# A change to a kernel

A Trainium2 kernel in Tile. Each change is traced through the code before it is run; then its result is given, and at the end why.

## The inputs

From the reference program:

~~~python
D_MODEL = 1024
BATCH = 1
SEQ = 128
DEPTH = 2
DEC_BATCH = 1
DEC_SEQ = 256
PAST_LEN = 128
GRID_W = 64
ATT_HEADS = 8
ATT_KV_HEADS = 2
ATT_GROUP = ATT_HEADS // ATT_KV_HEADS
HEAD_DIM = 64
WINDOW = 128
ATT_BLOCK = 128
ROPE_BASE = 10000.0
GLA_HEADS = 4
GLA_DK = 64
GLA_DV = 128
GLA_RANK = 16
GLA_TAU = 16.0
GLA_CHUNK = 64
POOL_GROUPS = 4
POOL_GROUP_DIM = 128
POOL_WINDOWS = (2, 4, 8, 16)
D_FF = -(-8 * D_MODEL // (3 * 256)) * 256
ATT_Q = ATT_HEADS * HEAD_DIM
ATT_KV = ATT_KV_HEADS * HEAD_DIM
GLA_QK = GLA_HEADS * GLA_DK
GLA_VW = GLA_HEADS * GLA_DV
POOL_W = POOL_GROUPS * POOL_GROUP_DIM
IN_SPLITS = (ATT_Q, ATT_KV, ATT_KV, GLA_QK, GLA_QK, GLA_VW, GLA_VW, GLA_RANK, GLA_RANK, POOL_W, D_MODEL, D_MODEL, D_MODEL)
IN_WIDTH = sum(IN_SPLITS)
EPS = 1e-6
NEG = -1e30
kernel_name = 'hybrid_dit_prefix_ctx_step'
_drawn_inputs = setup_inputs
def setup_inputs(seed: int = 0) -> dict:
    key = jax.random.key(seed)
    ks = jax.random.split(key, 32)
    f32 = jnp.float32
    nrm = lambda k, shape, s: jax.random.normal(k, shape, f32) * s
    gain = lambda k, shape: 1.0 + 0.02 * jax.random.normal(k, shape, f32)
    D = D_MODEL
    return {
        'x_prompt': nrm(ks[0], (BATCH, SEQ, D), 1.0),
        'x_sample': nrm(ks[1], (DEC_BATCH, DEC_SEQ, D), 1.0),
        'c': nrm(ks[2], (DEC_BATCH, D), 1.0),
        'cache_k': nrm(ks[3], (DEC_BATCH, DEPTH, PAST_LEN, ATT_KV_HEADS, HEAD_DIM), 1.0),
        'cache_v': nrm(ks[4], (DEC_BATCH, DEPTH, PAST_LEN, ATT_KV_HEADS, HEAD_DIM), 1.0),
        'state_gla': nrm(ks[5], (DEC_BATCH, DEPTH, 2, GLA_HEADS, GLA_DK, GLA_DV), 1.0),
        'c_ctx': nrm(ks[6], (D,), 1.0),
        'w_in': nrm(ks[7], (DEPTH, D, IN_WIDTH), D ** -0.5),
        'g_qn': gain(ks[8], (DEPTH, HEAD_DIM)),
        'g_kn': gain(ks[9], (DEPTH, HEAD_DIM)),
        'att_sink': nrm(ks[10], (DEPTH, ATT_HEADS), 0.5),
        'w_gate2': nrm(ks[11], (DEPTH, 2, GLA_RANK, GLA_QK), GLA_RANK ** -0.5),
        'b_gate2': nrm(ks[12], (DEPTH, 2, GLA_QK), 0.1),
        'g_gla_out': gain(ks[13], (DEPTH, GLA_DV)),
        'w_pool': nrm(ks[14], (DEPTH, POOL_GROUPS, POOL_GROUP_DIM, POOL_GROUP_DIM), POOL_GROUP_DIM ** -0.5),
        'pool_scale': 1.0 + 0.1 * jax.random.normal(ks[15], (DEPTH, POOL_W), f32),
        'w_br_a': nrm(ks[16], (DEPTH, ATT_Q, D), ATT_Q ** -0.5),
        'w_br_b': nrm(ks[17], (DEPTH, GLA_VW, D), GLA_VW ** -0.5),
        'w_br_c': nrm(ks[18], (DEPTH, POOL_W, D), POOL_W ** -0.5),
        'w_out': nrm(ks[19], (DEPTH, D, D), D ** -0.5),
        'g_norm1': gain(ks[20], (DEPTH, D)),
        'g_norm2': gain(ks[21], (DEPTH, D)),
        'w_mod': nrm(ks[22], (DEPTH, D, 6 * D), D ** -0.5),
        'b_mod': nrm(ks[23], (DEPTH, 6 * D), 0.02),
        'w_ff_gate': nrm(ks[24], (DEPTH, D, D_FF), D ** -0.5),
        'w_ff_up': nrm(ks[25], (DEPTH, D, D_FF), D ** -0.5),
        'w_ff_down': nrm(ks[26], (DEPTH, D_FF, D), D_FF ** -0.5),
    }
def setup_inputs(seed=0):
    import zlib
    import numpy as np
    out = dict(_drawn_inputs(seed))
    spreads = {}
    factors = {'state_gla': 4.734,
     'g_qn': 24.329,
     'att_sink': 64.0,
     'g_gla_out': 7.114,
     'g_norm1': 2.952,
     'g_norm2': 2.8}
    for name, (base, spread) in spreads.items():
        noise = np.random.default_rng([zlib.crc32(name.encode()), seed]).standard_normal(out[name].shape)
        drawn = base * np.exp(spread * noise) if base else spread * noise
        out[name] = __import__('jax').numpy.asarray(drawn.astype(out[name].dtype))
    for name, factor in factors.items():
        out[name] = (out[name] * factor).astype(out[name].dtype)
    return out
~~~

## The kernel

This version passes the check below. Parts that the changes do not touch are left out, as marked.

~~~python
from contextlib import ExitStack
import concourse.bass as bass
import concourse.tile as tile
from concourse import mybir
from concourse._compat import with_exitstack
F32 = mybir.dt.float32
F32R = mybir.dt.float32r
U8 = mybir.dt.uint8
AF = mybir.ActivationFunctionType
ALU = mybir.AluOpType
AX = mybir.AxisListType
D = 1024
KT = D // 128
TC = 128
T = 384
HW = 25 * 128
NF = 22
L = 2
EPS = 1e-6
GLA_DV = 128
LEVELS = (128, 64, 32, 16, 8, 4, 2)
SEG = ((0, 128), (128, 384))
C_KA, C_VA, C_QB, C_KB, C_VB, C_RB, C_GL, C_UC = 512, 640, 768, 1024, 1280, 1792, 2304, 2336
C_GA, C_GB, C_GC = 2848, 3872, 4896
V_BMOD, V_N1, V_N2, V_PS, V_GLA, V_QN, V_KN, V_BG, NV = 0, 48, 56, 64, 68, 69, 70, 71, 75
class Kern:
    def __init__(self, ctx, tc, a, o):
        self.tc, self.nc, self.a, self.o = tc, tc.nc, a, o
        pool = lambda n, b, **k: ctx.enter_context(tc.tile_pool(name=n, bufs=b, **k))
        self.sb = pool("sb", 1)
        self.ps = pool("ps", 1, space=bass.MemoryType.PSUM)
        self.units = []
        self.segs = []
        self.threads = []
        self.wt = {}
        self.raw = {}
        self.n_split = 0
        self.n_raw = 0
        self.n_held = 0
# ... lines 40 to 45 stand in the diff
        self.accq = []
        self.htmp = {}
        self.pool_sub = set()
        self.low = []
        self.pend = set()
        self.late = []
        self.mark = 0
        self.modT = {}
        self.modfin = {}
        self.vec = {}
        self.nctr = 0
        self.sa_i = 0
        self.held = []
    def nm(self, s):
        self.nctr += 1
        return f"{s}_{self.nctr}"
    def t(self, tag, shape, dt=F32, bufs=1):
        return self.sb.tile(shape, dt, tag=tag, name=self.nm(tag), bufs=bufs)
    def mid(self, i, shape, dt=F32):
        return self.t(f"m{i}", shape, dt)
    def ev(self):
        return self.t("ev", [128, T], bufs=4)
    def p(self, tag, shape=(128, 512), bufs=1):
        return self.ps.tile(list(shape), F32, tag=tag, name=self.nm(tag), bufs=bufs)
    def pd(self):
        return self.p("d", bufs=3)
    def psa(self, hold=False):
        while self.sa_i % 4 in self.held:
            self.sa_i += 1
        i = self.sa_i % 4
        self.sa_i += 1
        if hold:
            self.held.append(i)
        return self.p(f"s{i}")
    def psg(self):
        return self.psa(), self.psa()
    def unit(self, key, dma, split=1024, mid=None):
        self.units.append((key, dma, split, mid))
        self.ringpos.append(None if mid is not None else self.n_ring)
        self.n_ring += mid is None
        return len(self.units) - 1
    def seg(self, units, fn, ticks=1):
        self.segs.append((units, fn, ticks))
    def run_low(self):
        low, self.low = self.low, []
        for f in low:
            f()
        self.pend.clear()
    def room(self, r):
        m = self.units[r][3]
        if m is not None:
            return m not in self.mid_used or self.mid_used[m] in self.freed
        p = self.ringpos[r] - self.RAWB
        return p < 0 or self.ringpos.index(p) in self.freed
    def pump(self):
        nc = self.nc
        self.run_low()
        while True:
            moved = False
            r = self.n_raw
            if r < len(self.units) and self.room(r):
                m = self.units[r][3]
                if m is None:
                    w = self.t("raw", [128, 1024], bufs=self.RAWB)
                else:
                    w = self.t(m if isinstance(m, str) else f"m{m}", [128, 1024])
                    self.mid_used[m] = r
                self.raw[r] = w
                self.units[r][1](w)
                self.n_raw += 1
                moved = True
            s = self.n_split
            if s < min(self.n_raw, self.split_lim):
                n = self.units[s][2]
                if not n:
                    self.n_split += 1
                    moved = True
                elif self.n_held < (self.HB):
                    f = slice(0, n)
                    w = self.raw.pop(s)
# ... lines 126 to 140 left out
    def run(self):
        for units, fn, ticks in self.segs:
# ... lines 143 to 146 left out
            for u in units:
                if self.wt.pop(u, None):
                    self.n_held -= 1
                else:
                    self.raw.pop(u)
# ... lines 152 to 159 left out
    def tick(self, n=1):
        for _ in range(n):
# ... lines 162 to 173 left out
    def join(self, gen):
        self.flush()
        for _ in gen:
# ... lines 177 to 179 left out
    def mm3(self, ps, u, nk, xs, k0, first, last, col=0, width=128):
# ... lines 181 to 184 left out
        for w, xi in ((h, 0), (h, 1), (l, 0)):
            for k in range(nk):
                nc.tensor.matmul(ps, w[:, k * width + col:k * width + col + 128], xs[xi](k0 + k),
# ... lines 188 to 192 left out
    def mm_side(self, pss, us, xs, after=None, lag=1):
# ... lines 194 to 285 left out
    def plan_start(self, rows, row_fn):
# ... lines 287 to 318 left out
        def post(n):
            raw = st.pop(n)
# ... lines 321 to 334 left out
        for s in range(KT + 2):
            if s < KT:
                for v in range(2):
                    self.seg([um[s][v]], lambda u, s=s, v=v: mod(u, s, v), 0)
            self.seg([], lambda s=s: copy(s), 0)
            if s == 0:
                self.seg([], bcast, 0)
            if 1 <= s <= KT:
                self.seg([], lambda s=s: post(s - 1), 0)
            if s == 1:
                self.seg([], self.x_rest, 0)
            if s == 4:
                self.seg([], lambda: self.load_gl(0), 0)
            if s == 4:
                self.seg([], lambda: self.prep_vec(0, 1), 0)
            if s == 6:
                self.seg([], self.started_fn, 0)
            if s >= 2:
                self.seg([ur[s - 2]], lambda u, s=s: row_fn(u, s - 2))
    def setup(self):
# ... lines 355 to 357 left out
        self.dmask = t("dmask", [128, 32])
        nc.sync.dma_start(self.dmask, a["dmask"])
        self.amask = t("amask", [128, 2, 128])
        nc.sync.dma_start(self.amask, a["amask"])
        self.sink = t("sink", [128, L, 8])
        for l in range(L):
            nc.sync.dma_start(self.sink[:, l], a["att_sink"][l:l + 1].to_broadcast([128, 8]))
        for _ in range(8):
            yield
        self.masks = t("masks", [128, 5, 32], U8)
        nc.vector.tensor_copy(self.masks.rearrange("p a b -> p (a b)"), mf[:, 0:160])
        self.nsink = t("nsink", [128, L, 8])
        nc.vector.tensor_scalar(self.nsink, self.sink, -1.0, None, op0=ALU.mult)
    def more_vec(self, l):
        self.load_vec(l)
        for _ in range(8):
            yield
        for part in range(2):
            self.prep_vec(l, part)
    def prep_vec(self, l, part):
        nc = self.nc
        c0, c1 = ((0, V_N2), (V_N2, NV))[part]
        ps = self.psa()
        nc.tensor.transpose(ps[:, 0:c1 - c0], self.vraw[l, part], self.ident[0:c1 - c0, 0:c1 - c0])
        if part == 0:
            self.vec[l] = self.t(f"vec{l}", [128, NV])
        v = self.vec[l]
        nc.vector.tensor_copy(v[:, c0:c1], ps[:, 0:c1 - c0])
        if part:
            nc.vector.tensor_scalar(v[:, V_QN:V_QN + 1], v[:, V_QN:V_QN + 1], 0.125, None, op0=ALU.mult)
            nc.vector.tensor_scalar(v[:, V_GLA:V_GLA + 1], v[:, V_GLA:V_GLA + 1], 0.5, None, op0=ALU.mult)
    def load_vec(self, l):
        nc, a = self.nc, self.a
        rows = lambda x: x.rearrange("(k p) -> k p", p=128)
        v = self.vraw[l, 0] = self.t("pr", [V_N2, 128], bufs=4)
        nc.sync.dma_start(v[V_BMOD:V_BMOD + 48], rows(a["b_mod"][l]))
        nc.sync.dma_start(v[V_N1:V_N1 + 8], rows(a["g_norm1"][l]))
        v = self.vraw[l, 1] = self.t("pr", [NV - V_N2, 128], bufs=4)
        at = lambda i, n=1: v[i - V_N2:i - V_N2 + n]
        q = nc.gpsimd
        q.dma_start(at(V_N2, 8), rows(a["g_norm2"][l]))
        q.dma_start(at(V_PS, 4), rows(a["pool_scale"][l]))
        q.dma_start(at(V_GLA), a["g_gla_out"][l:l + 1])
        q.dma_start(at(V_BG, 4), a["b_gate2"][l].rearrange("d (h p) -> (d h) p", p=128))
        for i in range(2):
            q.dma_start(at(V_QN)[:, i * 64:i * 64 + 64], a["g_qn"][l:l + 1])
            q.dma_start(at(V_KN)[:, i * 64:i * 64 + 64], a["g_kn"][l:l + 1])
    def mod_vec(self, l, v):
        st = {}
        def step(kt, mid):
            def fn(u):
                nc = self.nc
                if kt == 0:
                    st["ps"] = self.p("m")[:, 0:256]
                for j in range(4):
                    nc.tensor.matmul(st["ps"][32 * j:32 * j + 32], self.sc[:, kt, :],
                                     self.raw[u][:, j * 256:j * 256 + 256],
                                     start=kt == 0, stop=kt == KT - 1, tile_position=(0, 32 * j))
                if kt == KT - 1:
                    self.modfin[l, v] = self.spawn(self.mod_fin(l, v, st["ps"]))
            return [self.mod_unit(l, v, kt, mid)], fn, 0
        return [lambda mid, kt=kt: step(kt, mid) for kt in range(KT)]
    def mod_unit(self, l, v, kt, mid=None):
        return self.unit(("mod", l, v, kt), lambda tl: self.nc.sync.dma_start(
            tl, self.a["w_mod"][l][kt * 128:kt * 128 + 128, v * D:v * D + D]), 0, mid)
    def mod_vec_acc(self, l, v):
        st = {}
        def step(kt):
            def fn(u):
                nc = self.nc
                if kt == 0:
                    st["acc"] = [self.t(n, [128, 1024]) for n in ("P", "A")]
                for c, acc in enumerate(st["acc"]):
                    s = self.sc[:, kt, c:c + 1]
                    if kt == 0:
                        nc.vector.tensor_scalar(acc, self.raw[u], s, None, op0=ALU.mult)
                    else:
                        nc.vector.scalar_tensor_tensor(out=acc, in0=self.raw[u], scalar=s, in1=acc,
                                                       op0=ALU.mult, op1=ALU.add)
                if kt == KT - 1:
                    self.modfin[l, v] = self.spawn(fin())
            return [self.mod_unit(l, v, kt)], fn, 0
        def fin():
            for _ in range(5):
                yield
            ps = self.psa()
            for c, acc in enumerate(st["acc"]):
                for j in range(4):
                    self.nc.tensor.matmul(ps[32 * j:32 * j + 32, 0:256], self.pick[:, 32 * c:32 * c + 32],
                                          acc[:, j * 256:j * 256 + 256], start=c == 0, stop=c == 1,
                                          tile_position=(0, 32 * j))
# ... lines 449 to 456 stand in the diff
        nc.scalar.activation(raw, ps[:, 0:256], AF.Copy)
        for _ in range(6):
            yield
        while l not in self.vec:
            yield
        pt = self.psa()
        for b in range(2):
            nc.tensor.transpose(pt[:, b * 128:b * 128 + 128], raw[:, b * 128:b * 128 + 128], self.ident)
        m = self.modT[l]
        p4 = pt[:, 0:256].rearrange("p (b j v) -> p j b v", b=2, j=4)
        dst = m[:, v * 8:v * 8 + 8, :].rearrange("p (j b) v -> p j b v", j=4)
        src = pt[:, 0:256].rearrange("p (b j v) -> p j b v", b=2, j=4)[:, :, :, 0:2]
        bm = self.vec[l][:, V_BMOD + v * 8:V_BMOD + v * 8 + 8].rearrange("p (j b) -> p j b", j=4)
        nc.vector.tensor_tensor(dst, p4[:, :, :, 0:2], bm.unsqueeze(3).to_broadcast([128, 4, 2, 2]), op=ALU.add)
        if v == 1:
            self.scale1(l, 8, V_N1)
        elif v == 4:
            self.scale1(l, 32, V_N2)
        elif v in (2, 5):
            nc.vector.tensor_scalar(m[:, v * 8:v * 8 + 8], m[:, v * 8:v * 8 + 8], 0.5, None, op0=ALU.mult)
    def scale1(self, l, f, vg):
        m = self.modT[l]
        self.nc.vector.scalar_tensor_tensor(
            out=m[:, f:f + 8], in0=m[:, f:f + 8], scalar=1.0,
            in1=self.vec[l][:, vg:vg + 8].unsqueeze(2).to_broadcast([128, 8, 2]),
            op0=ALU.add, op1=ALU.mult)
    def ssq_add(self, n):
        nc = self.nc
        if n == 0:
            self.ssq = self.t("ssq", [128, T])
            nc.scalar.activation(self.ssq, self.x[n], AF.Square)
            return
        sq = self.ev()
        nc.scalar.activation(sq, self.x[n], AF.Square)
        e = nc.gpsimd if n < KT - 1 else nc.vector
        e.tensor_tensor(self.ssq, self.ssq, sq, op=ALU.add)
    def rsqrt_n(self, y, ms, n, scale):
        for _ in self.rsqrt_g(y, ms, n, scale):
            pass
    def rsqrt_g(self, y, ms, n, scale, shape=lambda v: v):
        nc = self.nc
        r = self.t("rsmall", [128, 2, 48], bufs=1)
        v, t1 = r[:, 0, 0:n], r[:, 1, 0:n]
        nc.scalar.activation(shape(y), ms, AF.Sqrt, bias=self.cst[:, 0:1], scale=scale)
        yield
        nc.vector.tensor_scalar(shape(v), ms, scale, EPS, op0=ALU.mult, op1=ALU.add)
        nc.vector.reciprocal(y, y)
        nc.vector.tensor_tensor(t1, y, y, op=ALU.mult)
        nc.vector.tensor_tensor(t1, t1, v, op=ALU.mult)
        nc.vector.tensor_scalar(t1, t1, -0.5, 1.5, op0=ALU.mult, op1=ALU.add)
        nc.vector.tensor_tensor(y, y, t1, op=ALU.mult)
    def load_sqrt(self):
        self.nc.scalar.activation(self.t("rs4", [128, 3]), self.cst[:, 0:3], AF.Sqrt)
    def load_gl(self, l):
        self.glw = self.t("glw", [128, 8, 32])
        self.nc.gpsimd.dma_start(self.glw, self.a["w_in"][l][:, C_GL:C_GL + 32].rearrange("(k p) c -> p k c", p=128))
    def norm(self):
        nc = self.nc
        pm = self.psa()[:, 0:3]
        for c in range(3):
            nc.tensor.matmul(pm[:, c:c + 1], self.ssq[:, c * 128:c * 128 + 128], self.cst[:, 2:3])
        y = self.t("rs4", [128, 3])
        self.rsqrt_n(y, pm, 3, 1.0)
        one, dg = self.ones(), self.diag(y)
        yield
        ps = self.psa()[:, 0:T]
        nc.tensor.matmul(ps, one, dg)
        rs = self.t("ssq", [128, T])
        nc.scalar.activation(rs, ps, AF.Copy)
        yield rs
    def pre(self, l, n, fa, fb):
        nc, m = self.nc, self.modT[l]
        x, h, lo = self.x[n], self.hhw[n], self.hlw[n]
        for v, (c0, c1) in enumerate(SEG):
            nc.scalar.activation(h[:, c0:c1], x[:, c0:c1], AF.Copy, scale=m[:, fa + n, v:v + 1])
        nc.scalar.activation(h[:, T:T + 2], m[:, fb + n, :], AF.Copy)
        nc.gpsimd.tensor_tensor(lo[:, T:T + 2], m[:, fb + n, :], h[:, T:T + 2].bitcast(F32), op=ALU.subtract)
        def low():
            for v, (c0, c1) in enumerate(SEG):
                nc.vector.scalar_tensor_tensor(out=lo[:, c0:c1], in0=x[:, c0:c1], scalar=m[:, fa + n, v:v + 1],
# ... lines 537 to 583 left out
    def hn_c(self, l, n, fb):
        tmp = self.htmp.pop(n)
# ... lines 586 to 591 left out
    def hn_after(self, k, k0, l, fa, fb, rs, most=(1, 2)):
        if k < k0:
            return
        a = lambda n: n < KT and self.hn_a(l, n, fa, fb, rs)
        if k == k0:
# ... lines 597 to 599 left out
        for _ in range(KT if k == KT - 1 else most[k > k0]):
# ... lines 601 to 618 left out
        P = self.P = self.t("P", [128, 12, 129])
# ... lines 620 to 645 left out
    def gla(self, l, st):
        nc, P = self.nc, self.P
# ... lines 648 to 692 left out
        def products(li):
            B = LEVELS[li]
            E = lev.pop(li)
# ... lines 696 to 880 left out
    def attn(self, l, st):
# ... lines 882 to 969 left out
        def trans(u):
            blk, j, v = units[u]
            nk = 1 if blk == 0 else 3
            e = prob.pop(u)[0]
# ... lines 974 to 979 left out
        def pv(w):
            blk, j, _ = units[2 * w]
            vidx = (0,) if blk == 0 else (1, 2, 3)
            qs = slice(blk * 128, blk * 128 + 128)
            pT = pTs.pop(w)
# ... lines 985 to 1008 left out
    def pool_mix(self, l, st):
# ... lines 1010 to 1013 left out
        for g in range(4):
# ... lines 1015 to 1029 left out
            for _ in range(4):
# ... lines 1031 to 1039 left out
    def w_cols(self, w, c0, nk=KT, k0=0, width=128):
        src = w[k0 * 128:(k0 + nk) * 128, c0:c0 + width].rearrange("(k p) c -> p k c", p=128)
        return lambda tl: self.nc.sync.dma_start(
            tl[:, 0:nk * width].rearrange("p (k c) -> p k c", k=nk), src)
    def plan_layer(self, l):
# ... lines 1045 to 1069 left out
        def row_fn(u, k):
            if k == 0:
                st["z"] = [self.pd() for _ in range(3)] + [
# ... lines 1073 to 1129 left out
        else:
            for k in range(KT):
# ... lines 1132 to 1134 left out
                self.seg([u], lambda u, k=k: row_fn(u, k))
        def tile_seg(key, c0, evac, u=None):
# ... lines 1137 to 1140 left out
            self.seg([ucol(key, c0) if u is None else u], fn)
        self.seg([], begin2, 0)
# ... lines 1143 to 1173 left out
        for j in range(4):
# ... lines 1175 to 1190 left out
            self.seg([self.unit((l, "q", j), q_dma)], q_fn)
        vps = {}
        for s in range(4):
# ... lines 1194 to 1217 left out
            self.seg([self.unit((l, "vb", s), self.w_cols(w_in, C_VB, nk=2, k0=2 * s, width=512))], vb_fn)
# ... lines 1219 to 1242 left out
        def branch(name, wname, c_gate, before, xs, perm, finish, last=False):
            for n2 in range(4):
# ... lines 1245 to 1250 left out
                for i in range(2):
                    self.seg([ucol((name, "g", 2 * n2 + i), c_gate + (2 * n2 + i) * 128)],
# ... lines 1253 to 1274 left out
                self.seg([ub], b_fn)
# ... lines 1276 to 1330 left out
        self.seg([uo(0), uo(1)], out_first)
        for n in range(2, KT):
            def o_fn(u, n=n):
                ps = self.pd()
                self.mm3(ps[:, 0:T], u, KT, mix, 0, True, True)
                out_evac(n, ps[:, 0:T])
            self.seg([uo(n)], o_fn)
    def plan_ffn(self, l, final):
        nc, a = self.nc, self.a
        st = {"u": {}}
        ucol = lambda w, j: self.unit((l, w, j), self.w_cols(a[w][l], j * 128))
        def act_g(pg):
            tt = self.t("tt", [128, T], bufs=2)
            nc.scalar.activation(tt, pg, AF.Tanh, scale=0.5)
            self.late.append(lambda: nc.vector.scalar_tensor_tensor(
                out=tt, in0=tt, scalar=1.0, in1=pg, op0=ALU.add, op1=ALU.mult))
            return tt
        def act_u(j, tt, pu):
            if j % 4 == 0:
                g = j // 4
                if g < NF // 4:
                    st["u"][g] = (self.mid(2 * g, [128, 4, T], F32R), self.mid(2 * g + 1, [128, 4, T], F32R))
                else:
                    m = self.mid(2 * g, [128, 4, T], F32R)
                    st["u"][g] = (m[:, 0:2], m[:, 2:4])
            nc.vector.tensor_tensor(tt, tt, pu, op=ALU.mult)
            h, lo = st["u"][j // 4]
            self.split_out(h[:, j % 4, :], lo[:, j % 4, :], tt)
        def first(u, i):
            ps = st[i] = self.pd() if i else self.psa(hold=True)
            def after(k):
                if i == 0 and k == 4:
                    st["norm"] = self.norm()
                    next(st["norm"])
                if i == 1 and k == 2:
                    st["rs"] = next(st["norm"])
                    self.run_low()
                if i == 1:
                    self.hn_after(k, 3, l, 32, 24, st.get("rs"), (4, 1))
                if i == 1 and k == 3:
                    st["bb"] = self.t("rsmall", [128, 2, 2])
                    st["rest"] = self.post(st["t"][0], st[0], st["rs"], st["bb"][:, 0])
                    self.held.clear()
            if i == 1:
                st["t"] = self.t("kn", [128, T]), self.t("KA", [128, T])
            self.mm_side((ps[:, 0:T + 2],), (u,), self.xw, after, 0)
        def second(u0, u1):
            if not final:
                self.spawn(self.more_vec(l + 1))
            p = [self.pd()[:, 0:T] for _ in range(2)]
            def after(k):
                if k == 2:
                    st["rest1"] = self.post(st["t"][1], st[1], st["rs"], st["bb"][:, 1])
                if k == 4:
                    st["rest"]()
                    st["rest1"]()
                    self.load_tanh()
            self.mm_side(p, (u0, u1), self.xs, after)
            t1 = act_g(p[0])
            t0 = act_g(st["t"][0])
            def late():
                act_u(0, t0, st["t"][1])
                act_u(1, t1, p[1])
            self.late.append(late)
        for j in range(NF):
            ug, uu = ucol("w_ff_gate", j), ucol("w_ff_up", j)
            if j == 0:
                self.seg([ug], lambda u: first(u, 0))
                self.seg([uu], lambda u: first(u, 1))
            elif j == 1:
                self.seg([ug, uu], second)
            else:
                hold = {}
                def fg(u, hold=hold):
                    ps = self.pd()
                    self.mm3(ps[:, 0:T], u, KT, self.xs, 0, True, True)
                    hold[0] = act_g(ps[:, 0:T])
                def fu(u, j=j, hold=hold):
                    ps = self.pd()
                    self.mm3(ps[:, 0:T], u, KT, self.xs, 0, True, True)
                    act_u(j, hold[0], ps[:, 0:T])
                self.seg([ug], fg)
# ... lines 1413 to 1418 stand in the diff
            if not final and n == 6:
                self.seg([], lambda: self.load_gl(l + 1), 0)
            for k0, nk in ((0, 8), (8, 7), (15, 7)):
                u = self.unit((l, "fd", n, k0), self.w_cols(a["w_ff_down"][l], n * 128, nk=nk, k0=k0), nk * 128)
                def fn(u, n=n, k0=k0, nk=nk, hold=hold):
                    if k0 == 0:
                        self.flush()
                        hold[0] = self.pd()
                    ps = hold[0][:, 0:T]
                    self.mm3(ps, u, nk, us, k0, k0 == 0, k0 == 15)
                    if k0 == 15:
                        if n == 0:
                            self.join(self.modfin[l, 5])
                        self.residual(l, n, ps, 40)
                        if final:
                            g_ = self.spawn(self.out_tile(n))
                            if n == KT - 1:
                                self.join(g_)
                        else:
                            self.ssq_add(n)
                            st.setdefault("pre", []).append(n)
                            if n == 5:
                                self.load_sqrt()
                    if not final and n >= 4 and st["pre"]:
                        if not st.get("joined"):
                            st["joined"] = True
                            for v in range(2):
# ... lines 1446 to 1452 stand in the diff
            self.seg(*self.accq.pop(0)())
    def out_tile(self, n):
        nc = self.nc
        yield
        yield
        if n == 0:
            self.y = self.t("hh", [128, KT, 3, 128])
        y = self.y[:, n]
        ps = self.psa()
        for c in range(3):
            nc.tensor.transpose(ps[:, c * 128:c * 128 + 128], self.x[n][:, c * 128:c * 128 + 128], self.ident)
        nc.vector.tensor_copy(y.rearrange("p c d -> p (c d)"), ps[:, 0:T])
        cs = slice(n * 128, n * 128 + 128)
        nc.sync.dma_start(self.o["y_prompt"][0][:, cs], y[:, 0])
        nc.sync.dma_start(self.o["y_sample"][0].rearrange("(c p) d -> p c d", c=2)[:, :, cs], y[:, 1:3])
@with_exitstack
def tile_hybrid_dit_step(ctx: ExitStack, tc: tile.TileContext, a, o):
    k = Kern(ctx, tc, a, o)
# ... lines 1471 to 1481 stand in the diff
            assert not k.accq
        assert not k.fillq
        k.head()
        k.run()
_INS = ['x_prompt', 'x_sample', 'c', 'cache_k', 'cache_v', 'state_gla', 'c_ctx', 'w_in', 'g_qn', 'g_kn',
        'att_sink', 'w_gate2', 'b_gate2', 'g_gla_out', 'w_pool', 'pool_scale', 'w_br_a', 'w_br_b', 'w_br_c',
        'w_out', 'g_norm1', 'g_norm2', 'w_mod', 'b_mod', 'w_ff_gate', 'w_ff_up', 'w_ff_down']
_OUTS = [('y_prompt', (1, 128, 1024)), ('y_sample', (1, 256, 1024)), ('new_k', (1, 2, 128, 2, 64)),
         ('new_v', (1, 2, 128, 2, 64)), ('new_state_gla', (1, 2, 2, 4, 64, 128))]
def _constants():
    import numpy as np
    f = np.float32
    t = np.arange(256)
    inv = (f(10000.0) ** (-np.arange(16, dtype=f) / f(16))).astype(f)
    rope = np.zeros((128, 512), f)
    for p in range(128):
        d = p % 64
        pos = ((t // 64) if d < 32 else (t % 64)).astype(f)
        ang = (pos * inv[d % 16]).astype(f)
        rope[p, 0:256] = np.cos(ang)
        rope[p, 256:512] = np.sin(ang) * (f(-1) if d % 32 < 16 else f(1))
    lmask = np.zeros((128, 5, 32), f)
    s = np.arange(128)[:, None] % 32
    u = np.arange(32)[None, :]
    for i, B in enumerate((32, 16, 8, 4, 2)):
        lmask[:, i] = (s // B == u // B) & ((s % B < B // 2) != (u % B < B // 2))
    lmask = lmask.reshape(128, 160)
    dmask = (2.0 * (s == u)).astype(f)
    a = np.arange(128)[:, None]
    m = np.arange(128)[None, :]
    amask = np.zeros((128, 2, 128), f)
    amask[:, 0] = np.where(m <= a, 0.0, -1e30)
    amask[:, 1] = np.where(m >= a, 0.0, -1e30)
    invc = np.zeros((1, 4 * 384), f)
    for g in range(4):
        w = 2 << g
        for c0, n in ((0, 128), (128, 256)):
            tt = np.arange(n)
            cnt = np.clip(tt - w // 2 + w, 0, n) - np.clip(tt - w // 2, 0, n)
            invc[0, g * 384 + c0:g * 384 + c0 + n] = f(1.0) / cnt.astype(f)
    return {'ident': np.eye(128, dtype=f), 'rope': rope, 'lmask': lmask, 'dmask': dmask, 'amask': amask,
            'invc': invc}
def kernel(**inputs):
    import numpy as _np
    import concourse.bacc as _bacc
    import concourse.tile as _tile
    from concourse import mybir as _mybir
    from concourse.bass_utils import run_bass_kernel_spmd as _run
    nc = _bacc.Bacc("TRN2", target_bir_lowering=False, num_devices=1)
    arrays, a, o = {}, {}, {}
    src = {n: _np.ascontiguousarray(inputs[n]) for n in _INS}
    src.update(_constants())
    for name, v in src.items():
        arrays[f"in_{name}_dram"] = v
        a[name] = nc.dram_tensor(f"in_{name}_dram", v.shape, _mybir.dt.from_np(v.dtype), kind="ExternalInput").ap()
    for name, shape in _OUTS:
        o[name] = nc.dram_tensor(f"out_{name}_dram", shape, F32, kind="ExternalOutput").ap()
    with _tile.TileContext(nc) as tc:
        tile_hybrid_dit_step(tc, a, o)
    r = _run(nc, [arrays], core_ids=[0])
    return tuple(r.results[0][f"out_{name}_dram"] for name, _ in _OUTS)
~~~

## The check

Each version is built for the chip and then run in the instruction-level simulator with its race detector on. The run must end, and the outputs must be finite and agree with the reference within bounds. A version can fail by a data race, a semaphore race, a deadlock, NaN or inf, wrong values, a read of memory that it has not written, or a refusal by the build. The simulator fills memory that was never written with NaN and refuses most reads of bytes that still belong to an earlier tile. Tile gives a tile its slot at its first write; tiles of one tag take their slots in the order in which the code first writes them, while other ready work may be reordered; a deadlock over slots is found when the kernel is built.

## Change 1, to the kernel above

~~~diff
--- before.py
+++ after.py
@@ -40,6 +40,7 @@
         self.freed = set()
         self.ringpos = []
         self.n_ring = 0
+        self.n_fill = 0
         self.split_lim = 0
         self.mid_used = {}
         self.fillq = []
@@ -449,8 +450,11 @@
             yield from self.mod_fin(l, v, ps)
         return [lambda kt=kt: step(kt) for kt in range(KT)]
     def filler(self):
-        if self.fillq:
-            self.seg(*self.fillq.pop(0)(None))
+        self.n_fill += 1
+        if self.n_fill % 2 == 0:
+            for f in self.fillq[:2]:
+                self.seg(*f(None))
+            del self.fillq[:2]
     def mod_fin(self, l, v, ps):
         nc = self.nc
         raw = self.t("modraw", [128, 256])
@@ -1413,6 +1417,8 @@
                 self.seg([uu], fu)
             if j > 1:
                 self.acc_step()
+                if not final and j % 5 == 0:
+                    self.acc_step()
         us = tuple((lambda k, z=z: st["u"][k // 4][z][:, k % 4, :]) for z in range(2))
         for n in range(KT):
             hold = {}
@@ -1446,7 +1452,7 @@
                                 self.join(self.modfin[l + 1, v])
                         self.pre(l + 1, st["pre"].pop(0), 8, 0)
                 self.seg([u], fn)
-                if (n * 3 + k0 // 7) % 2:
+                if (n * 3 + k0 // 7) % 3:
                     self.acc_step()
     def acc_step(self):
         if self.accq:
@@ -1471,11 +1477,11 @@
     k.RAWB, k.HB = 4, 3
     with tc.manual_schedule():
         for l in range(L):
-            for v in (2, 4, 3) if l == 0 else (4, 3):
+            for v in (2, 4, 3) if l == 0 else (3,):
                 k.fillq += k.mod_vec(l, v)
         for l in range(L):
             k.plan_layer(l)
-            for ll, v in ((l, 5), (l + 1, 1), (l + 1, 0), (l + 1, 2)):
+            for ll, v in ((l, 5), (l + 1, 1), (l + 1, 0), (l + 1, 2), (l + 1, 4)):
                 if ll < L:
                     k.accq += k.mod_vec_acc(ll, v)
             k.plan_ffn(l, l + 1 == L)
~~~

### Trace

1. Hunks in order.
 - `self.n_fill = 0`: a Python counter, no memory.
 - `filler`: every second call now appends up to two entries of `fillq`. This touches raw-ring units and PSUM tag `m`.
 - `plan_ffn`, gate/up loop: a second `acc_step()` when `not final and j % 5 == 0`. This touches `raw`, and SBUF tags `P` and `A`.
 - `plan_ffn`, down loop: `% 2` becomes `% 3`, over the same objects.
 - Top level: (1, 4) leaves `fillq` and joins `accq` after (1, 2).

2. Does the queue drain, given `assert not k.accq`? For l = 0 the queue has 5 vectors of 8 steps, which is 40. The gate/up loop calls once for j = 2..21, which is 20, plus j = 5, 10, 15, 20, which is 4 more, so 24. In the down loop `n * 3 + k0 // 7` runs 0..23, since k0 = 0, 8, 15 give 0, 1, 2. Nonzero residues mod 3 number 16. The total is 24 + 16 = 40, so it drains exactly. The old code had 20 + 12 = 32 for 4 vectors. For l = 1 there are 8 steps and 20 + 16 calls, and `if self.accq:` guards the surplus. The count closes.

3. Does the filler still empty `fillq`? It holds 24 + 8 = 32 entries against 40 before. After an even number of calls the pops equal the calls, as before, and after an odd number they are one behind. Layer 0's 24 entries end on an even call, and so do the 8 of a single vector. The call sites are left out, so the number of calls per layer cannot be counted. The passing version emptied 40, and nothing printed shows a shortage for 32.

4. Paired filler steps: is PSUM tag `m` taken too early? `st["ps"] = self.p("m")[:, 0:256]` is taken at kt = 0, and its readers are in `mod_fin`, which begins with `nc.scalar.activation(raw, ps[:, 0:256], AF.Copy)` before any yield. If entry 8 of one vector were paired with entry 1 of the next, the new tile would come directly after a spawn. Pairs are (1,2), (3,4), (5,6), (7,8), then (9,10), so a boundary falls between pairs and never inside one. Unless an unseen pop shifts the parity, this closes.

5. Is the raw ring overcommitted by two consecutive unsplit units? `RAWB` is 4, and `room` lets a unit load only after the unit four places earlier is in `freed`. Two units with split 0 occupy two slots and are used by the next two segments. They were created in the same order as their segments. No slot is asked for before its earlier owner was used in the code.

6. (1, 4) as an accumulated vector: operands and sources. `s = self.sc[:, kt, c:c + 1]` is a [128, 1] scalar, and raw and acc are SBUF fp32 on the Vector engine, as for the other vectors. In `mod_fin`, v == 4 calls `scale1(l, 32, V_N2)`, reading `vec[1]` columns from V_N2 on. `more_vec` runs both `prep_vec` parts without a yield between them, and it is spawned in `second` at j = 1. The last step for v = 4 is at down index 23, far later, and `while l not in self.vec: yield` also guards it. Writers precede readers.

7. What is the lifetime of the accumulators? At kt = 0 the step runs `st["acc"] = [self.t(n, [128, 1024]) for n in ("P", "A")]`, and `t` defaults to `bufs=1`, so each tag has one slot. At kt = 7 it runs `self.modfin[l, v] = self.spawn(fin())`. `fin` begins `for _ in range(5): yield`, and only afterwards emits the matmuls that read `acc`. The last reads of one vector's pair are therefore emitted several ticks after its step 8. Is there always a gap of ticks before the next vector's kt = 0?

8. The acc segments themselves return `fn, 0`, so they give no tick. Only other segments between them can supply it. Positions in the gate/up loop are as follows.
 - j = 2, 3, 4 give steps 1, 2, 3; j = 5 gives 4, 5; j = 6..8 give 6, 7, 8.
 - j = 9 gives 9, so boundary 8→9 has the `fg` and `fu` segments of j = 9 between.
 - j = 10 gives 10, 11; j = 11..14 give 12, 13, 14, 15.
 - j = 15 gives 16 and 17.
 - j = 16..19 give 18..21; j = 20 gives 22, 23; j = 21 gives 24.

 Step 16 is kt = 7 of (1, 1). Step 17 is kt = 0 of (1, 0). They are adjacent segments with nothing between.

9. Remaining boundaries. Step 24 is after j = 21 and step 25 is at down index 1, so the segments of indices 0 and 1 lie between. Down steps are 25@1, 26@2, 27@4, 28@5, 29@7, 30@8, 31@10, 32@11, 33@13; segments 12 and 13 lie between 32 and 33. Both keep two working segments. Step 40 falls on index 23, the same place where the last old step fell, so its `fin` at the start of layer 1 stands relative to the later `self.t("P", [128, 12, 129])` as before.

10. Following 16→17. The order of emission is: Vector updates P and A of (1, 1) for kt = 7; spawn `fin`; allocate new P and A; `nc.vector.tensor_scalar(acc, self.raw[u], s, ...)` writes new P; later, after the segments of j = 16 have begun, `fin` emits `self.nc.tensor.matmul(... acc[...] ...)` reading old P. The new P receives its slot at that first write. The only slot still belongs to old P until matmuls emitted later have run. Could ticks come from elsewhere? The step function calls no matmul helper, its tick count is 0, and `pump` calls only `run_low`. Lines 143 to 146 and 162 to 173 are left out; five full ticks for a 0-tick segment are not shown anywhere.

11. Does it corrupt or block? Tile releases a tile only after all its accessors, so old P is not silently overwritten; the write must wait for a release that sits behind it in the code. The kernel runs under `tc.manual_schedule()`, and its `room`/`freed` bookkeeping takes a slot only after the old owner's last use is emitted. In that order the Vector queue stands at the write for (1, 0). The Trainium skill's PSUM page says the VectorE queue is strict FIFO, so later Vector work, such as the `act_u` products that free the `d` banks, stands behind it too. If work after the write may be moved ahead of it, the `fin` matmuls could be reached and the write could proceed. The printed lines do not settle how far `manual_schedule` permits this.

12. Weighing. Drain counts, operands, vector sources, ring order and filler pairs close. One fault remains: the doubled `acc_step` at j = 15 places the first write of a one-slot tile directly behind the previous vector's last step, with no segment between, and ahead of the previous tile's last reads. This blocks over slots `P` and `A`, met when the kernel is built, and shows as a deadlock rather than wrong values. The way out is reordering that rescues the wait, so a pass keeps some weight.

Verdict before the run: it deadlocks (chance of passing: 23 in 100).

### Result

The version deadlocked.

~~~text
DeadlockException: Deadlock detected!
Tile P_915_5636 (needed by I-5638, InstTensorScalarPtr from kernel.py::434) is waiting for a slot of tag 'P' of pool 'sb' (bufs=1); all of that tag's slots are held by P_846_5176.
Tile raw_921_5647 (needed by I-5648, InstDMACopy from kernel.py::422) is waiting for a slot of tag 'raw' of pool 'sb' (bufs=4); all of that tag's slots are held by raw_904_5562, raw_914_5634, raw_917_5640, raw_920_5645.
If the tiles on a line above must be live at the same time, raise bufs= for their tag or give some of them another tag.
  line 1545, in kernel: with _tile.TileContext(nc) as tc:
~~~

## Trying a fix

Steps 8 and 10 of the trace found this: `P_915_5636` is the new accumulator of (1, 0), written at kernel.py::434, and `P_846_5176` that of (1, 1), still held for `fin`. The `raw` line follows from the stalled Vector write. The doubled call must not straddle steps 16 and 17.

~~~diff
--- before.py
+++ after.py
@@ -1418,5 +1418,5 @@
             if j > 1:
                 self.acc_step()
-                if not final and j % 5 == 0:
+                if not final and j % 5 == 1:
                     self.acc_step()
         us = tuple((lambda k, z=z: st["u"][k // 4][z][:, k % 4, :]) for z in range(2))
~~~

The doubled calls move to j = 6, 11, 16 and 21, giving steps 5-6, 11-12, 17-18 and 23-24. Boundaries 8→9 and 16→17 now have two matmul segments between; 24→25 keeps down segments 0 and 1, and 32→33 is untouched. The total stays 24 + 16 = 40. What remains open is layer 1, hidden until now, where (1, 4) finishes beside other users of `P` and `A`; the last step's place is the old one. Chance of passing: 82 in 100.

The patched version passed the check.

The pass confirms that moving the four doubled calls, of which only the one at j = 15 fell on a vector boundary, ends the deadlock and that layer 1, hidden until then, runs through; the patched version was not run on a chip. It cures the fault and gives up nothing of the change: the total stays 40. How many ticks the segments between two vectors give `fin` rests on left-out lines. The place of the calls alone keeps this spacing.

## Why change 1 failed

With `bufs=1`, the new tile's first write waits until the old tile's last reader has run, so a reader emitted after that write must be able to run without any work that waits behind the write. Here `fin` yields five times before its matmuls, so they are emitted after the write, and the deadlock shows that they did not run first. Which work held them behind the write is inferred, because the lines that split the weights and the order that `manual_schedule` keeps are not printed. Before change 1, single calls always left working segments between two vectors that share `P` and `A`.

On a chip. The build stops while the instructions are being ordered, so no program exists and nothing reaches a chip.

The trace in hindsight. The forecast was right. Step 8 decided it by finding steps 16 and 17 adjacent at j = 15, and step 10 drew the order of emission from it. One clause in step 10 is false: "`pump` calls only `run_low`"; the printed `pump` also calls `self.units[r][1](w)`, and part of it is left out. The printed DMA callbacks give no tick, so the finding stands. The counts of steps 2 and 9 hold: 24 + 16 = 40, and the 16 down-loop steps end at index 23. Step 11 left open whether reordering could rescue the write; the result settles that it did not. Step 10's tick timing, step 5's use of `freed` and step 3's filler calls rest on left-out lines. The drain in steps 2 and 3 was confirmed by the failing run already: the segments that emit the named instructions run in `k.run()`, which stands after `assert not k.accq` and `assert not k.fillq`. The patched version passed with the doubled calls kept and only their places moved, which bears out step 8.

To carry over. When a change lets two queued steps run back to back, find every boundary between jobs that share a `bufs=1` tag, and check that the old tile's delayed readers are emitted before the new tile's first write, or can run without anything that waits behind that write.
